# A change to a kernel

A Trainium2 kernel in raw Bass. Each change is traced through the code before it is run; then its result is given, and at the end why.

## The inputs

From the reference program:

~~~python
D_MODEL = 1024
BATCH = 1
SEQ = 512
DEPTH = 2
CHUNK = 64
N_MIXERS = 2
RET_HEADS = 4
RET_DK = D_MODEL // RET_HEADS
RET_DV = 2 * RET_DK
RET_QK = RET_HEADS * RET_DK
RET_VW = RET_HEADS * RET_DV
ROPE_BASE = 10000.0
ATT_HEADS = 16
ATT_DH = D_MODEL // ATT_HEADS
PAST_CHUNKS = 8
BAND_PAST = PAST_CHUNKS * CHUNK
BAND = (PAST_CHUNKS + 1) * CHUNK
MAX_REL = 256
REL_TABLE = MAX_REL + CHUNK
D_FF = 4 * D_MODEL
EPS = 1e-6
DEPTH_2 = 1
HEAD_DIM = 64
A_HEADS = 4
B_HEADS = 4
C_HEADS = 8
C_KV_HEADS = 2
A_W = A_HEADS * HEAD_DIM
B_W = B_HEADS * HEAD_DIM
C_QW = C_HEADS * HEAD_DIM
C_KVW = C_KV_HEADS * HEAD_DIM
N_BRANCH = 3
IN_SIZES = (A_W, A_W, A_W, B_W, B_W, B_W, B_HEADS, C_QW, C_KVW, C_KVW, D_MODEL, D_MODEL, D_MODEL)
IN_COLS = sum(IN_SIZES)
MOBA_BLOCK = 256
MOBA_TOPK = 3
Q_BLOCK = 128
WINDOW = 128
NUM_BUCKETS = 32
MAX_DISTANCE = 4096
D_FF_2 = 2816
CONV_WIDTH = 3
NEG = -1e30
SCALE = HEAD_DIM ** -0.5
_drawn_inputs = setup_inputs
def setup_inputs(seed=0):
    out = dict(first_inputs(seed))
    for name, value in second_inputs(seed + 1).items():
        if name != "x":
            out[name + "_2"] = value
    return out
def setup_inputs(seed=0):
    import zlib
    import numpy as np
    out = dict(_drawn_inputs(seed))
    spreads = {}
    factors = {'ret_gn_g': 4.621,
     'att_rel_bias': 23.024,
     'b_f_2': 22.136,
     'sinks_2': 7.701,
     'conv_b_2': 4.025,
     'mlp_norm_g': 4.037,
     'ln1_2': 3.106,
     'ln2_2': 3.851}
    for name, (base, spread) in spreads.items():
        noise = np.random.default_rng([zlib.crc32(name.encode()), seed]).standard_normal(out[name].shape)
        drawn = base * np.exp(spread * noise) if base else spread * noise
        out[name] = __import__('jax').numpy.asarray(drawn.astype(out[name].dtype))
    for name, factor in factors.items():
        out[name] = (out[name] * factor).astype(out[name].dtype)
    return out
~~~

## The kernel

This version passes the check below. Parts that the changes do not touch are left out, as marked.

~~~python
from contextlib import ExitStack
import numpy as np
import concourse.bass as bass
from concourse import mybir
F32 = mybir.dt.float32
F32R = mybir.dt.float32r
ALU = mybir.AluOpType
ACT = mybir.ActivationFunctionType
P = 128
S = 512
D = 1024
KT = D // P
TT = S // P
EPS = 1e-6
NEG = -1e30
HIGHEST = 3.4028235e38
UNIT = 1024
RING = 4
LEAD = 3
RH, RK, RV, CH = 4, 256, 512, 64
AH = 16
REL_MAX, REL_TABLE = 256, 320
BUCKETS, MAX_DISTANCE = 32, 4096
HEAD, WINDOW = 64, 128
FF2 = 2816
PAIRS = FF2 // P
PART_BETWEEN = (2, 4, 6)
GROUPS = [6, 6, 6, 4]
SCALE = HEAD ** -0.5
NORMS, BOTH = 7, 4
SUMMED = [0, 7, 14, 21, 28, 35, 42]
GN_ROWS = 4
ROW_OF = {0: 1, 1: GN_ROWS + 1, 2: GN_ROWS + 2, 3: GN_ROWS + 3, BOTH: GN_ROWS + 4, 5: GN_ROWS + 6, NORMS - 1: GN_ROWS + 7}
INVERTED = {0: 0, 1: 7, 2: 11, 3: 12, BOTH: 16, 5: 21, NORMS - 1: 22}
PAD = 112
STRIP = 640
C_MIX0, C_MLP0, C_MIX1, C_MLP1, C_FIN, C_LN1, C_LN2, C_LNF = [8 * n for n in range(8)]
C_BOTH = -1
C_GN = 64
C_CW = C_GN + RH * RV // P
C_CB = C_CW + 3 * 2 * PAIRS
N_COLS = C_CB + 2 * PAIRS
U_RET = 12 + 3 * 16 + 4
U_MLP = 64
U_ATT = 2 + 8 + 14 + 8
U_HEADS = 5 + 13
U_MERGE = 4 * KT
# ... lines 48 to 54 stand in the diff
T_AT, T_W = [0, 512, 896, 1152], [512, 384, 256, 128]
CP_AT, CP_W = [0, 128, 384, 640], [128, 256, 256, 256]
CT_AT, CT_W = [0, 256, 512, 768], [256, 256, 256, 128]
TURNED = [(5, 0), (6, 0), (7, 0), (6, 384)]
TURNED_WINDOW = [(5, 0), (5, 256), (6, 0), (6, 256)]
HYB_UNITS = {-1: 0, 0: 1, 1: 0, 2: 1, 3: 0, 4: 1, 5: 0, 6: 1, 7: 0, 9: 0, 11: 0}
QK_OF = [4, 4, 4, 4, 4, 2, 2, 2]
QK_LO = [0, 4, 8, 12, 16, 20, 22, 24]
QK_HI_OF = [6, 6, 6, 6, 6, 2, 2, 2]
QK_HI = [0, 6, 12, 18, 24, 30, 32, 34]
GATE_STEPS = {8: 0, 10: 1, 12: 2, 13: 3, 14: 4, 15: 5}
SINK_OF = [j + 4 * half for j in range(4) for half in range(2)]
WHOLE, HALVES = [(0, 1, 2, 3)], [(3, 2), (1, 0)]
PARTS = {"att": HALVES, "hyb": HALVES}
QUARTER, BLOCK = S // 2, UNIT // 2
B11, T1, B21, B22, T2, T3, T4 = range(7)
def nth_a11(n):
    return 5 * n + 1
def nth_s1(n):
    return 5 * n + 2 if n else 3
def nth_a12(n):
    return 5 * n + 3 if n else 4
def nth_s2(n):
    return 5 * n + 4 if n else 5
def nth_s3(n):
    return 5 * n + 5 if n else 2
S3_SLOT, A22_SLOT = [1, 7, 4, 4], [4, 1, 7, 7]
BIAS_BEFORE = 16 * (AH // 2)
BIAS_COUNT = [BIAS_BEFORE + n if n else None for n in
              [16 + 16 * (n // 2) for n in range(16)]]
class Lin:
    def __init__(self, b, a=0, i=None):
        self.b, self.a, self.i = b, a, i
    def __add__(self, n):
        return Lin(self.b + n, self.a, self.i)
    def __sub__(self, n):
        return self + -n
    def __mul__(self, n):
        return Lin(self.b * n, self.a * n, self.i)
    def __floordiv__(self, n):
        assert self.a % n == 0
        return Lin(self.b // n, self.a // n, self.i)
    def __mod__(self, n):
        assert self.a % n == 0
        return self.b % n
    def val(self):
        if not self.a or self.i is None:
            return self.b
        x = self.i if self.a == 1 else self.i * self.a
        return x + self.b if self.b else x
    def fold(self, m):
        return Lin(self.b % m, self.a, self.i)
    def positive(self):
        return self.b > 0 or bool(self.a)
def lin(x):
    return x if isinstance(x, Lin) else Lin(x)
def holder(sem):
    k = [0]
    def hold(eng, *waits):
        counts = [lin(count).val() for _, count in waits]
        counts = [c if isinstance(c, int) else eng.to_reg(c) for c in counts]
        if any(not isinstance(c, int) for c in counts):
            k[0] = k[0] % 16 + 1
# ... lines 118 to 141 left out
def build(nc, stream, x_t, cols, wf, f_bias, sinks, rel_pad, rel_2, c_rope, c_decay, c_sq, c_tri,
# ... lines 143 to 146 left out
    with ExitStack() as ctx:
# ... lines 148 to 171 left out
        colv = sb("colv", [P, N_COLS])
# ... lines 173 to 180 left out
        def col(n):
            n = lin(n)
            return colv[:, n.b:n.b + 1] if not n.a else colv[:, bass.ds(n.val(), 1)]
# ... lines 184 to 191 left out
        gains_2 = small[:, 5, 8:16]
# ... lines 193 to 202 left out
        x_landed = [sem(f"x_landed{j}") for j in range(KT)]
        cols_landed = sem("cols_landed")
# ... lines 205 to 227 left out
        gains_made = sem("gains_made")
# ... lines 229 to 370 left out
            a = (b != T1) * (b - T2 + 1) * QUARTER
            return tf[:, a:a + n * QUARTER]
        def block_at(slot):
            return wh_all[:, slot * BLOCK:(slot + 1) * BLOCK], wl_all[:, slot * BLOCK:(slot + 1) * BLOCK]
        def weights(u, row, k):
            return raw[:, (u + row) % RING, k * BLOCK:(k + 1) * BLOCK]
        pf = [arena[:, n * 1280:(n + 1) * 1280] for n in range(2)]
        af = [f_at(5), f_at(6)]
        bias = [f_at(7), f_at(8)]
        vf = arena[:, 9 * S:17 * S].rearrange("p (a t d) -> p a t d", a=8, t=TT)
        of = [f_at(9 + n) for n in range(KT)]
        sq2 = [f_at(9 + n) for n in range(4)]
        acc2 = f_at(13)
        def pair_tile(pair, a=0, b=P):
            if not pair.a:
                return arena[a:b, (9 + pair.b) * S:(10 + pair.b) * S]
            return arena[a:b, bass.ds((pair * S + 9 * S).val(), S)]
        def mf_at(c):
            return mf[:, c.b, :] if not c.a else arena[:, bass.ds((c * S + 9 * S).val(), S)]
        q_st, kh_st, kl_st = [r_at(0), r_at(1)], [r_at(2), r_at(3)], [r_at(4), r_at(5)]
        pt_h, pt_l = arena_r[:, 8 * S:8 * S + 1280], arena_r[:, 8 * S + 1280:8 * S + 2560]
        vs = r_at(13, 2).rearrange("p (t n) -> p t n", t=TT)
        ao_h = [r_at(15 + n) for n in range(KT)]
        ao_l = [r_at(23 + n) for n in range(6)] + [r_at(6 + n) for n in range(2)]
        hv = [r_at(13 + 2 * n, 2).rearrange("p (a n) -> p a n", a=4) for n in range(TT)]
        hc = r_at(21, 2).rearrange("p (a n) -> p a n", a=4)
        def two_heads(ap):
            return ap.rearrange("p (a d) -> p a d", d=HEAD)
        def shared_bank(t, tiles):
            return banks[(2, tiles % 2, (tiles + 1) % 2, 3)[t]]
        def value_hi(tile):
            return tile.rearrange("p a (h k d) -> p (a h) k d", h=2, k=2)[:, :, 0, :]
        def value_lo(tile):
            return tile.rearrange("p a (h k d) -> p (a h) k d", h=2, k=2)[:, :, 1, :]
        shared = arena_r[:, 6 * S:6 * S + KT * 2 * SHARED_W].rearrange("p (k b n) -> p k b n", k=KT, b=2)
        shared_hi, shared_lo = (shared[:, :, b, 0:P] for b in range(2))
        wf_hi, wf_lo = (shared[:, :, b, P:SHARED_W] for b in range(2))
        shared_part = [sq[:, t, 0:SHARED_W] for t in range(TT)]
        shared_sum = [sq[:, t, S // 2:S // 2 + SHARED_W] for t in range(TT)]
        f_sum = sq[:, :, S // 2 + P:S // 2 + SHARED_W]
        tri_sb, cum_sb = f_at(16), arena[0:4, 15 * S:16 * S]
        tri_r = r_at(23)
        oh = [r_at(n) for n in range(KT)]
        ol = [r_at(8 + n) for n in range(KT)]
        gf = [f_at(n) for n in range(3)]
        gate_0 = [sq[:, n, :] for n in range(4)] + [f_at(7), f_at(8)]
        mt = [f_at(3 + n) for n in range(4)]
        mf = arena[:, 9 * S:17 * S].rearrange("p (c n) -> p c n", c=KT)
        mg_h = [r_at(16 + n) for n in range(KT)]
        mg_l = [r_at(24 + n) for n in range(5)] + [x_hi[:, KT - 1, :], x_lo[:, KT - 1, :], r_at(2)]
        cz = [arena[:, n * 520:n * 520 + S + 2] for n in range(4)]
        cy = [f_at(5 + n) for n in range(4)]
        sf = [f_at(9), f_at(10)]
        sh_all = arena_r[:, 0:12 * S].rearrange("p (c n) -> p c n", c=12)
        sl_all = arena_r[:, 12 * S:24 * S].rearrange("p (c n) -> p c n", c=12)
        g_row = f_at(11, 2)
        tok = [[f_at(13 + 2 * n + half) for half in range(2)] for n in range(2)]
        tok_sum = [[small[:, 10, 2 * n + half:2 * n + half + 1] for half in range(2)] for n in range(2)]
        tok_part = [small[:, 10, 4 + n:5 + n] for n in range(2)]
        block = ctx.enter_context(nc.Block())
        @block.sync
        def _(sp):
# ... lines 433 to 441 stand in the diff
                for j in range(RING):
                    u = Lin(RING + j, RING, i)
                    wait(sp, lo_ready, u - (RING - 1))
                    sp.dma_start(raw[:, j, :], flat[bass.ds((u * P).val(), P), :]).then_inc(raw_landed[j], 16)
            for u in range(N_UNITS // RING * RING, N_UNITS):
                wait(sp, lo_ready, u - (RING - 1))
                sp.dma_start(raw[:, u % RING, :], flat[u * P:(u + 1) * P, :]).then_inc(raw_landed[u % RING], 16)
            by_feature = out[0:D * HALF].rearrange("(d n) -> d n", n=HALF)
            by_token = out[D * HALF:D * S].rearrange("(t d) -> t d", d=D)
            for m in range(KT // 2):
                wait(sp, out_ready, 2 * m + 2)
                rows = by_feature[2 * m * P:(2 * m + 2) * P, :]
                sp.dma_start(rows.rearrange("(a p) n -> p a n", p=P), h[:, 2 * m:2 * m + 2, 0:HALF]).then_inc(stored, 16)
            for n in range(2):
                wait(sp, tok_out_b, n + 1)
                sp.dma_start(by_token[n * P:n * P + P, S:2 * S], tok[n][1]).then_inc(stored, 16)
            sp.wait_ge(stored, 32 + 16 * KT)
        @block.tensor
        def _(pe):
            at = Place()
            def mm3(dst, left, right, start, stop, check=True):
                (lh, ll), (rh, rl) = left, right
                kw = {} if check else {"skip_group_check": True}
                pe.matmul(dst, lh, rh, start=start, stop=False, **kw)
                pe.matmul(dst, lh, rl, start=False, stop=False, **kw)
                return pe.matmul(dst, ll, rh, start=False, stop=stop, **kw)
            def xs(k):
                return x_hi[:, k, :], x_lo[:, k, :]
            def w_at(slot, a, b):
                return w_hi[:, slot, a:b], w_lo[:, slot, a:b]
            def proj(src=xs, n=KT, first=None, hooks={}, bank=None, apart=0):
                slot = at.u % RING
                wait(pe, lo_ready, at.u + 1)
                rotating = bank is None
                if rotating:
                    bank = banks[at.t % 2]
                    wait(pe, tile_read, at.t - 1 - apart)
                for k in range(n):
                    if k in hooks:
                        hooks[k]()
                    if first:
                        for s, base in first:
                            wait(pe, s, lin(base) + (k + 1))
                    m = mm3(bank[:, :], w_at(slot, k * P, k * P + P), src(k), k == 0, k == n - 1)
                m.then_inc(products_done, 1)
                at.step(1, 1 if rotating else 0)
            def first_tokens(kk):
                slot = at.u % RING
                wait(pe, hi_ready, at.u + 1)
                for k in range(2):
                    j, cols_k = 2 * kk + k, slice(k * S, k * S + S)
                    def part(xk, wk, start, stop):
                        for t in range(TT):
                            m = pe.matmul(banks[4 + t][:, :], xk[:, j, t * P:t * P + P], wk[:, slot, cols_k],
                                          start=start, stop=stop)
                        return m
                    wait(pe, xh_ready, j + 1)
                    part(x_hi, w_hi, j == 0, False)
                    if kk == 0:
                        wait(pe, lo_ready, at.u + 1)
                        part(x_hi, w_lo, False, False)
                    wait(pe, xl_ready, j + 1)
# ... lines 504 to 639 left out
            for _ in range(WARM):
# ... lines 641 to 942 left out
                            (sh_all[:, c, 0:HALF], sl_all[:, c, 0:HALF]), k == 0, k == 3)
                m.then_inc(products_done, 1)
                at.pe, at.t = at.pe + 1, at.t + 1
            token_tile(0, 0)
            wait(pe, tile_read, t0 + 6)
            residual(1)
            token_tile(0, 1, {1: sum_half})
            token_tile(1, 0)
            token_tile(1, 1)
            at.u = at.u + 4
            assert at.u.b == N_UNITS
        @block.scalar
        def _(act):
            hold = holder(xh_ready)
            at = Place()
            next_split_made = [False]
            def split(ahead=LEAD, freed=None):
                if next_split_made[0]:
                    next_split_made[0] = False
                    return
                u = at.u + ahead
                if u.a == 0 and u.b >= N_UNITS:
                    return
                wait(act, raw_landed[u % RING], (u // RING + 1) * 16)
                wait(act, products_done, at.pe if freed is None else freed)
                if u.a == 0 and u.b == U_SHARED:
                    by_tile = raw[:, u % RING, :].rearrange("p (k n) -> p k n", k=KT)
                    act.activation(shared_hi, by_tile, ACT.Copy).then_inc(hi_ready, 1)
                    return
                act.activation(w_hi[:, u % RING, :], raw[:, u % RING, :], ACT.Copy).then_inc(hi_ready, 1)
            def gain_of(gain, j):
                return gains_2[:, j:j + 1] if gain == C_BOTH else col(gain + j)
            def hi_of(j, gain, ready, count):
                wait(act, ready, count)
                act.activation(x_hi[:, j, :], h[:, j, :], ACT.Copy, scale=gain_of(gain, j)).then_inc(xh_ready, 1)
            def hi_and_square(q, n, j, gain, ready, count):
                hi_of(j, gain, ready, count)
                if j >= 4:
                    wait(act, acc_sum, SUMMED[n] + max(1, j - 4))
                act.activation(sq[:, j % 4, :], h[:, j, :], ACT.Square).then_inc(sq_ready, 1)
                if n == BOTH:
                    if j >= 4:
                        wait(act, sum2, max(1, j - 4))
                    act.activation(sq2[j % 4], h[:, j, :], ACT.Square, scale=col(C_FIN + j)).then_inc(sq2_ready, 1)
            def square_only(n, j, ready, count):
                wait(act, ready, count)
                if j >= 4:
                    wait(act, acc_sum, SUMMED[n] + max(1, j - 4))
                act.activation(sq[:, j % 4, :], h[:, j, :], ACT.Square).then_inc(sq_ready, 1)
            def sum_his(n):
                if n:
                    split()
                    next_split_made[0] = True
                wait(act, acc_sum, SUMMED[n + 1])
                act.activation(row_h, acc[:, :], ACT.Copy).then_inc(row_hi, 1)
                if n == BOTH:
                    wait(act, sum2, 8)
                    act.activation(row2_h, acc2, ACT.Copy).then_inc(row_hi, 1)
            def root_row(n):
                wait(act, row_done, ROW_OF[n])
                dst = rbc[:, :] if n != BOTH else r_first
                act.activation(dst, banks[3][:, :], ACT.Sqrt, bias=eps_col, scale=1.0 / D).then_inc(row_root, 1)
# ... lines 1005 to 1013 stand in the diff
            act.wait_ge(cols_landed, 16)
            hi_of(0, C_MIX0, x_landed[0], 16)
            square_only(0, 0, x_landed[0], 16)
            for j in range(1, KT):
# ... lines 1018 to 1023 stand in the diff
                for c in range(2):
                    wait(act, rope_ready, hd * 4 + (2 * x + c + 1))
                    act.activation(rqk_h[2 * x + c], qkf[c], ACT.Copy).then_inc(rope_hi, 1)
            def y_his(hd, cs=range(4), last=False):
                for c in cs:
                    wait(act, y_ready, hd * 4 + (c + 1))
                    act.activation(y_home(last)[0][c], oc[c], ACT.Copy).then_inc(y_hi, 1)
            def value_splits(n):
                for _ in range(n):
                    split()
                    at.step(1, 0)
            def gate(hd, c):
                wait(act, tile_read, at.t)
                act.activation(sg[c], sg[c], ACT.Silu).then_inc(gate_ready, 1)
            def ret_head(hd, first, last=False):
                if first:
                    value_splits(1)
                    sum_his(0)
                    value_splits(1)
                split()
                if first:
                    root_row(0)
                at.step()
                split()
                if not first:
                    wait(act, row_done, hd + 1)
                    act.activation(acc[:, :], banks[2][:, :], ACT.Sqrt, bias=eps_col, scale=1.0 / RV)\
                        .then_inc(row_root, 1)
                at.step()
                rope_his(hd, 0)
                split()
                at.step()
                split()
                if not first:
                    y_his(hd - 1)
                at.step()
                rope_his(hd, 1)
                value_splits(2 if first else 4)
                wait(act, products_done, at.pe)
                if first:
                    act.wait_ge(rcol_ready, 1)
                for t in range(TT):
                    act.activation(sq[:, t, :], banks[4 + t][:, :], ACT.Copy, scale=rcol[:, t:t + 1],
                                   accum_out=v_sum[:, t:t + 1]).then_inc(v_scaled, 1)
                def centred_hi(t):
                    wait(act, v_mean, hd * 4 + (t + 1))
                    act.activation(rv_h[t], sq[:, t, :], ACT.Identity, bias=v_neg[:, t:t + 1]).then_inc(v_hi, 1)
                if not first:
                    for n in range(2 if last else 4):
                        split()
                        at.step(2, 2)
                        for t in ((2 * n, 2 * n + 1) if last else (n,)):
                            centred_hi(t)
                if first:
                    centred_hi(0)
                else:
                    split()
                for j in range(4):
                    wait(act, ret_p, hd * 4 + (j + 1))
                    act.activation(rp_h[:, T_AT[j]:T_AT[j] + T_W[j]], pf_ret[:, T_AT[j]:T_AT[j] + T_W[j]],
                                   ACT.Copy).then_inc(ret_p_hi, 1)
                    if first and j < 3:
# ... lines 1086 to 1124 left out
            def last_tiles(q, n, gain, per_unit, final=False):
                for j in range(KT):
# ... lines 1127 to 1130 left out
                    if final:
                        square_only(n, j, tile_read, at.t)
# ... lines 1133 to 1326 left out
            act.wait_ge(gains_made, 1)
# ... lines 1328 to 1512 left out
        def _(dve):
# ... lines 1514 to 1521 left out
                if u.a == 0 and u.b >= N_UNITS:
                    return
                wait(dve, hi_ready, u + 1)
                s = u % RING
                if u.a == 0 and u.b == U_SHARED:
                    by_tile = raw[:, s, :].rearrange("p (k n) -> p k n", k=KT)
                    dve.tensor_tensor(shared_lo, by_tile, f32(shared_hi), ALU.subtract).then_inc(lo_ready, 1)
                    return
                dve.tensor_tensor(w_lo[:, s, :], raw[:, s, :], f32(w_hi[:, s, :]), ALU.subtract).then_inc(lo_ready, 1)
            def x_lo_of(q, j, gain):
                wait(dve, xh_ready, 8 * q + j + 1)
                g = gains_2[:, j:j + 1] if gain == C_BOTH else col(gain + j)
                dve.scalar_tensor_tensor(x_lo[:, j, :], h[:, j, :], g, f32(x_hi[:, j, :]),
                                         ALU.mult, ALU.subtract).then_inc(xl_ready, 1)
            def sum_los(n):
                split()
                next_split_made[0] = True
                if n == BOTH:
                    wait(dve, acc_sum, SUMMED[n + 1])
                    wait(dve, sum2, 7)
                    dve.scalar_tensor_tensor(acc2, acc[:, :], EPS, acc2, ALU.mult, ALU.add).then_inc(sum2, 1)
                wait(dve, row_hi, ROW_OF[n])
                dve.tensor_tensor(row_l, acc[:, :], f32(row_h), ALU.subtract).then_inc(row_lo, 1)
                if n == BOTH:
                    wait(dve, row_hi, ROW_OF[n] + 1)
                    dve.tensor_tensor(row2_l, acc2, f32(row2_h), ALU.subtract).then_inc(row_lo, 1)
            def invert(n, k=None):
                wait(dve, row_root, ROW_OF[n] + (n == BOTH))
                part = rbc[:, :] if k is None else rbc[:, k * P:k * P + P]
                dve.reciprocal(part, part).then_inc(row_inverse, 1)
            def columns_of(n):
                wait(dve, row_inverse, INVERTED[n] + 1)
                for t in range(TT):
                    m = dve.tensor_tensor_reduce(acc[:, t * P:t * P + P], rbc[:, t * P:t * P + P], ident[:, :], 1.0, 0.0,
                                                 ALU.mult, ALU.add, rcol[:, t:t + 1])
                m.then_inc(rcol_ready, 1)
            def make_diag(r, high, low, of, k):
                n = r.shape[1]
                eye = ident[:, :].unsqueeze(1).broadcast_to([P, n, P])
                r_hi, r_lo = rp_hi[:, 0:n], rp_lo[:, 0:n]
                dve.tensor_copy(r_hi.bitcast(F32R), r).then_inc(of, 1)
                dve.tensor_tensor(high, eye, r.unsqueeze(2).broadcast_to([P, n, P]), ALU.mult)
                wait(dve, of, lin(k) * 2 - 1)
                dve.tensor_tensor(r_lo, r, r_hi, ALU.subtract).then_inc(of, 1)
                wait(dve, of, lin(k) * 2)
                return dve.tensor_tensor(low, eye, r_lo.unsqueeze(2).broadcast_to([P, n, P]), ALU.mult)
            def scaled(dst, n_bank=None):
                wait(dve, products_done, at.pe)
                bank = banks[(at.t - 1) % 2 if n_bank is None else n_bank]
                return dve.tensor_tensor(dst, bank[:, :], rbc[:, :], ALU.mult)
            def add_tile(j, bank=None):
                wait(dve, products_done, at.pe)
                src = banks[(at.t - 1) % 2 if bank is None else bank]
                dve.tensor_tensor(h[:, j, :], src[:, :], h[:, j, :], ALU.add).then_inc(tile_read, 1)
            def sum_square(k):
                wait(dve, sq_ready, k + 2)
                if k:
                    dve.wait_ge(acc_sum, k)
                dve.tensor_tensor(acc[:, :], acc[:, :] if k else sq[:, 0, :], sq[:, (k + 1) % 4, :], ALU.add)\
                    .then_inc(acc_sum, 1)
            dve.memset(eps_col, EPS)
            dve.memset(eps_2, EPS * EPS)
            dve.memset(ones[:, :], 1.0).then_inc(consts_made, 1)
            for j in range(KT):
# ... lines 1586 to 1599 stand in the diff
            def y_scale(hd, c):
                scale = banks[2] if hd.b == RH - 1 else acc
                dve.scalar_tensor_tensor(oc[c], oc[c], col(hd * 4 + (C_GN + c)), scale[:, :],
                                         ALU.mult, ALU.mult).then_inc(y_scaled, 1)
            def y_gate(hd, c):
                wait(dve, y_scaled, hd * 4 + (c + 1))
                dve.tensor_tensor(oc[c], oc[c], sg[c], ALU.mult).then_inc(y_ready, 1)
            def y_low(hd, c):
                yh, yl = y_home(True)
                wait(dve, y_hi, hd * 4 + (c + 1))
                dve.tensor_tensor(yl[c], oc[c], f32(yh[c]), ALU.subtract).then_inc(y_lo, 1)
            def gn_invert(hd, k):
                wait(dve, row_root, hd + 2)
                half = acc[:, k * HALF:(k + 1) * HALF]
                dve.reciprocal(half, half).then_inc(row_inverse, 1)
            def y_of(hd):
                wait(dve, row_inverse, hd * 2 + 3)
                y_scale(hd, 0)
                y_scale(hd, 1)
                wait(dve, gate_ready, hd * 4 + 4)
                y_gate(hd, 0)
                y_scale(hd, 2)
                y_gate(hd, 1)
                y_scale(hd, 3)
                y_gate(hd, 2)
                y_gate(hd, 3)
            def value_splits(n):
                for _ in range(n):
                    split()
                    at.step(1, 0)
            def rotate(hd, x, part, first=False):
                wait(dve, products_done, at.pe)
                src = banks[2 + part if first and x else (at.t - 1) % 2][:, :]
                if part == 0:
                    dve.tensor_tensor(rt[0], src, cosr, ALU.mult)
                    dve.tensor_tensor(rt[1], src, sinr, ALU.mult).then_inc(tile_read, 1)
                    return
                dve.tensor_tensor(rt[2], src, sinr, ALU.mult)
                dve.tensor_tensor(rt[3], src, cosr, ALU.mult).then_inc(tile_read, 1)
                wait(dve, rope_lo, hd * 4 + 2 * x)
                wait(dve, tile_read, at.t)
                dve.tensor_tensor(qkf[0], rt[0], rt[2], ALU.subtract).then_inc(rope_ready, 1)
                dve.tensor_tensor(qkf[1], rt[1], rt[3], ALU.add).then_inc(rope_ready, 1)
            def out_tile(j):
                at.pe, at.t = at.pe + 1, at.t + 1
                add_tile(j)
            def ret_head(hd, first, last=False):
                if first:
                    sum_los(0)
                    dve.tensor_copy(strip_sb[:, 0:512], banks[2][0:12, 0:512]).then_inc(strip_copied, 1)
                    value_splits(2)
                    invert(0)
                else:
                    split()
                if first:
                    dve.wait_ge(stored, 32)
                    wait(dve, row_inverse, INVERTED[0] + 1)
                    dve.tensor_tensor(cosr, cosr, rbc[:, :], ALU.mult)
                    dve.tensor_tensor(sinr, sinr, rbc[:, :], ALU.mult).then_inc(tables_made, 1)
                    dve.wait_ge(tables_made, 1)
                    dve.wait_ge(masks_ready, 1)
                at.step()
# ... lines 1662 to 1684 left out
                for t in range(TT):
                    wait(dve, v_scaled, hd * 4 + (t + 1))
                    dve.tensor_scalar(v_neg[:, t:t + 1], v_sum[:, t:t + 1], -1.0 / RV, None, ALU.mult).then_inc(v_mean, 1)
# ... lines 1688 to 1702 left out
                for j, (b, o) in enumerate([(2, 0), (3, 0), (narrow, 0), (narrow, 256)]):
                    wait(dve, ret_scores, hd * 4 + (j + 1 if j != 2 else 4))
                    dve.tensor_tensor(pf_ret[:, T_AT[j]:T_AT[j] + T_W[j]], banks[b][:, o:o + T_W[j]],
                                      decay[:, 0:T_W[j]], ALU.mult).then_inc(ret_p, 1)
# ... lines 1707 to 1713 left out
                for c in range(4):
                    split()
                    if c == 3:
                        if last:
                            wait(dve, gn_done, 1)
                            dve.tensor_scalar(gn_ms, banks[3][:, 0:4], 1.0 / RV, EPS, ALU.mult, ALU.add)\
# ... lines 1720 to 1758 left out
            def norm_h(j):
                dve.scalar_tensor_tensor(h[:, j, :], h[:, j, :], col(C_FIN + j), r_first, ALU.mult, ALU.mult)\
# ... lines 1761 to 1937 left out
            def mlp(n, g):
# ... lines 1939 to 1949 left out
                for j in range(KT):
# ... lines 1951 to 1954 left out
                    dve.scalar_tensor_tensor(uf[j % 2], zf[j % 2], 0.0, zf[j % 2], ALU.max, ALU.mult)\
# ... lines 1956 to 1999 left out
            def qk_tile(sm, n, split_before):
                wait(dve, sm.qk_lo, split_before)
                wait(dve, products_done, at.pe)
                dve.scalar_tensor_tensor(af[n], banks[(at.t - 1) % 2][:, :], (SCALE, 1.0)[n], rbc[:, :],
                                         ALU.mult, ALU.mult).then_inc(tile_read, 1)
# ... lines 2005 to 2124 left out
            for t in range(TT):
                wait(dve, hyb_vh, t + 1)
                dve.scalar_tensor_tensor(value_lo(hv[t]), two_heads(banks[4 + t][:, :]), rcol[:, t:t + 1],
                                         f32(value_hi(hv[t])), ALU.mult, ALU.subtract).then_inc(hyb_vl, 1)
            dve.wait_ge(small_in, 48)
            dve.tensor_scalar(nsink, sink_b, -1.0, None, ALU.mult).then_inc(sink_ready, 1)
            split()
            for t in range(TT):
                dve.wait_ge(shared_low, t + 1)
                dve.scalar_tensor_tensor(shared_sum[t], shared_bank(t, at.t.b)[:, 0:SHARED_W], rcol[:, t:t + 1],
                                         shared_part[t], ALU.mult, ALU.add)\
# ... lines 2136 to 2145 left out
            for s in range(-1, 17):
# ... lines 2147 to 2188 left out
                if s == -1:
# ... lines 2190 to 2193 left out
                    dve.scalar_tensor_tensor(fn, fl, -1.0, fl, ALU.mult, ALU.min).then_inc(f_step, 1)
# ... lines 2195 to 2209 left out
            def gates(c, between=None):
                for g, b in enumerate((0, 1, 5)):
# ... lines 2212 to 2214 left out
                    dve.tensor_tensor(gf[g], banks[b][:, :], rbc[:, :], ALU.mult).then_inc(gate_read, 1)
                    if between:
                        between(g)
            def branches(c, gate):
# ... lines 2219 to 2222 left out
                for g in range(3):
                    wait(dve, gate_sig, c * 3 + (g + 1))
                    b = 5 + g if c.b == 1 and not c.a else 2 + g
                    dve.tensor_tensor(mt[g], banks[b][:, :], gate[g], ALU.mult).then_inc(branch_read, 1)
# ... lines 2227 to 2260 left out
            def taps(pair, n):
# ... lines 2262 to 2264 left out
                dve.scalar_tensor_tensor(y, z[:, 1:S + 1], col(k + (C_CW + 2 * PAIRS)), y, ALU.mult, ALU.add)\
                    .then_inc(conv_1, 1)
                wait(dve, conv_1, pair * 2 + (n + 1))
                dve.scalar_tensor_tensor(y, z[:, 0:S], col(k + C_CW), y, ALU.mult, ALU.add).then_inc(conv_2, 1)
            def product(pair):
# ... lines 2270 to 2272 left out
                dve.tensor_tensor(sf[par], cy[2 * par], cy[2 * par + 1], ALU.mult).then_inc(s_ready, 1)
# ... lines 2274 to 2309 left out
            at.pe, at.t = at.pe + 1, at.t + 1
            add_tile(0)
            los(Lin(PAIRS - 1))
            split()
            at.u = at.u + 1
            for j in range(1, KT):
                split()
                at.step()
                add_tile(j)
            def add_half(j):
                at.pe, at.t = at.pe + 1, at.t + 1
                wait(dve, products_done, at.pe)
                dve.tensor_tensor(h[:, j, 0:HALF], banks[4 + j % 4][:, 0:HALF], h[:, j, 0:HALF], ALU.add)\
                    .then_inc(tile_read, 1)
            def half_lo():
                wait(dve, row_hi, ROW_OF[NORMS - 1])
                dve.tensor_tensor(row_l[:, 0:HALF], acc[:, 0:HALF], f32(row_h[:, 0:HALF]), ALU.subtract)\
                    .then_inc(row_lo, 1)
            def invert_half():
                wait(dve, row_root, ROW_OF[NORMS - 1])
                dve.reciprocal(rbc[:, 0:HALF], rbc[:, 0:HALF]).then_inc(row_inverse, 1)
            def finish_half(js):
                wait(dve, row_inverse, INVERTED[NORMS - 1] + 1)
                for j in js:
                    dve.scalar_tensor_tensor(h[:, j, 0:HALF], h[:, j, 0:HALF], col(C_LNF + j), rbc[:, 0:HALF],
                                             ALU.mult, ALU.mult).then_inc(out_ready, 1)
            def token_gain(n):
                wait(dve, products_done, at.pe + 1)
                dve.tensor_tensor(tok[n][0], banks[4 * n][:, :], g_row[:, 0:S], ALU.mult).then_inc(tok_y, 1)
                at.pe = at.pe + 2
            def token_mean(n):
                wait(dve, tok_square, 2 * n + 1)
                dve.tensor_scalar(tok_part[n], tok_sum[n][0], 1.0 / D, EPS, ALU.mult, ALU.add).then_inc(tok_mean, 1)
                wait(dve, tok_square, 2 * n + 2)
                wait(dve, tok_mean, 2 * n + 1)
                dve.scalar_tensor_tensor(ms[:, 2 + n:3 + n], tok_sum[n][1], 1.0 / D, tok_part[n], ALU.mult, ALU.add)\
                    .then_inc(tok_mean, 1)
            def token_out(n):
                wait(dve, sd_ready, n + 1)
                dve.reciprocal(rcol[:, 2 + n:3 + n], sd[:, 2 + n:3 + n]).then_inc(rcol_ready, 1)
                wait(dve, rcol_ready, 3 + (n + 1))
                dve.scalar_tensor_tensor(tok[n][1], banks[4 * n + 1][:, :], rcol[:, 2 + n:3 + n], g_row[:, S:2 * S],
                                         ALU.mult, ALU.mult).then_inc(tok_out_b, 1)
            split()
            at.u = at.u + 4
            for j in range(KT):
                add_half(j)
            half_lo()
            dve.wait_ge(small_in, 80)
            token_gain(0)
            invert_half()
            finish_half(range(0, 4))
            token_mean(0)
            finish_half(range(4, 6))
            token_out(0)
            token_gain(1)
            finish_half(range(6, KT))
            token_mean(1)
            token_out(1)
        @block.gpsimd
        def _(pool):
            hold = holder(xh_ready)
# ... lines 2372 to 2377 stand in the diff
            pool.tensor_copy(rel_h, rel_sb[:, :]).then_inc(strip_split, 1)
            pool.tensor_copy(onehot_r, onehot_sb).then_inc(strip_split, 1)
            pool.wait_ge(strip_split, 1)
            pool.tensor_tensor(rel_l, rel_sb[:, :], f32(rel_h), ALU.subtract).then_inc(strip_split, 1)
            def sum_squares(n):
                wait(pool, sq_ready, 8 * n + 2)
                pool.tensor_tensor(acc[:, :], sq[:, 0, :], sq[:, 1, :], ALU.add).then_inc(acc_sum, 1)
                for k in range(1, 7):
                    wait(pool, acc_sum, SUMMED[n] + k)
                    wait(pool, sq_ready, 8 * n + k + 2)
                    pool.tensor_tensor(acc[:, :], acc[:, :], sq[:, (k + 1) % 4, :], ALU.add).then_inc(acc_sum, 1)
            def sum_both():
                for k in range(7):
                    if k:
                        wait(pool, acc_sum, SUMMED[BOTH] + k)
                    wait(pool, sq_ready, 8 * BOTH + k + 2)
                    pool.tensor_tensor(acc[:, :], acc[:, :] if k else sq[:, 0, :], sq[:, (k + 1) % 4, :], ALU.add)\
                        .then_inc(acc_sum, 1)
                    wait(pool, sum2, k)
                    wait(pool, sq2_ready, k + 2)
                    pool.tensor_tensor(acc2, acc2 if k else sq2[0], sq2[(k + 1) % 4], ALU.add).then_inc(sum2, 1)
            wait(pool, acc_sum, SUMMED[1])
            pool.dma_start(decay, c_decay[0:P, :]).then_inc(decay_landed, 16)
            pool.dma_start(wf_raw[:, :, :], wf).then_inc(small_in, 16)
            pool.dma_start(fb_b, f_bias.partition_broadcast(P)).then_inc(small_in, 16)
            pool.dma_start(sink_b, sinks.partition_broadcast(P)).then_inc(small_in, 16)
            pool.wait_ge(strip_copied, 2)
            pool.dma_start(strip_once, strip_sb).then_inc(strip_saved, 16)
            def y_los(hd):
                yh, yl = y_home(False)
                for c in range(4):
                    wait(pool, y_hi, hd * 4 + (c + 1))
                    pool.tensor_tensor(yl[c], oc[c], f32(yh[c]), ALU.subtract).then_inc(y_lo, 1)
            def ret_head(hd, first):
                if not first:
                    wait(pool, ret_p, hd * 4)
                    pool.dma_start(decay, c_decay[bass.ds((hd * P).val(), P), :]).then_inc(decay_landed, 16)
                for n in range(4):
                    if n == 2 and not first:
                        y_los(hd - 1)
                    wait(pool, rope_hi, hd * 4 + (n + 1))
                    pool.tensor_tensor(rqk_l[n], qkf[n % 2], f32(rqk_h[n]), ALU.subtract).then_inc(rope_lo, 1)
                for j in range(TT if not first else 0):
                    a, w = T_AT[j], T_W[j]
                    wait(pool, ret_p_hi, hd * 4 + (j + 1))
                    pool.tensor_tensor(rp_l[:, a:a + w], pf_ret[:, a:a + w], f32(rp_h[:, a:a + w]), ALU.subtract)\
                        .then_inc(ret_p_lo, 1)
                wait(pool, gn_sq, hd * 4 + 2)
                pool.tensor_tensor(acc[:, :], sq[:, 0, :], sq[:, 1, :], ALU.add).then_inc(gn_sum, 1)
                for c in (2, 3):
                    wait(pool, gn_sq, hd * 4 + (c + 1))
                    wait(pool, gn_sum, hd * 3 + (c - 1))
                    pool.tensor_tensor(acc[:, :], acc[:, :], sq[:, c, :], ALU.add).then_inc(gn_sum, 1)
            ret_head(Lin(0), True)
            with pool.Fori(0, RH - 1) as i:
                ret_head(Lin(1, 1, i), False)
            sum_squares(1)
            pool.wait_ge(strip_saved, 16)
            def mlp(n, g0, between=None):
                ready = g0 // 3 * 10
                pool.memset(arena[:, 9 * S:17 * S], 0.0).then_inc(sums_ready, 1)
                pool.wait_ge(row_inverse, INVERTED[n] + 4)
                pool.tensor_tensor(acc[:, :], rbc[:, :], rbc[:, :], ALU.mult).then_inc(sums_ready, 1)
# ... lines 2441 to 2445 left out
                for j in range(KT):
                    pool.tensor_tensor(down_sum[j], down_sum[j], acc[:, :], ALU.mult).then_inc(sums_ready, 1)
# ... lines 2448 to 2451 left out
            def normalise(sm, hd, par, window=False):
                inverted = 8 * len(sm.parts) + hd - 8 if window else hd * len(sm.parts)
                for n, part in enumerate(WHOLE if window else sm.parts):
                    hold(pool, (sm.rinv, inverted + (n + 1)))
                    for t in part:
                        a, w = (CP_AT[t], CP_W[t]) if window else (P_AT[t], P_W[t])
                        pool.tensor_scalar(pf[par][:, a:a + w], pf[par][:, a:a + w], rinv[par][:, t:t + 1], 1.0,
                                           ALU.mult, ALU.mult).then_inc(sm.probs, 1)
# ... lines 2460 to 2638 left out
def kernel(**inputs):
# ... lines 2640 to 2643 left out
    arrays = {
        "stream": units(a),
        "x_t": a["x"][0].T,
        "cols": np.concatenate([columns(v) for v in (
# ... lines 2648 to 2674 left out
~~~

## The check

Each version is built for the chip and then run in the instruction-level simulator with its race detector on. The run must end, and the outputs must be finite and agree with the reference within bounds. A version can fail by a data race, a semaphore race, a deadlock, NaN or inf, wrong values, a read of memory that it has not written, or a refusal by the build. The simulator fills memory that was never written with NaN and refuses most reads of bytes that still belong to an earlier tile. The race detector takes semaphore waits and drains, with what follows from them, as order. Queue order serves between TensorE's matmuls and transposes, except in the row-tile case below; on another engine it does not order a compute instruction's write after an earlier compute instruction's read, whatever the distance. It also counts as data races, when nothing orders them, two engines on one PSUM bank and 32-partition quadrant, reads included; two matmuls from different row tiles of one tiling mode into one bank and quadrant; and two Pool instructions in which different Q7 cores both read or both write the same 16 partitions, the cores being counted from each operand's start partition. A wait on an engine's compute instruction covers its earlier compute instructions. Most reads of SBUF or PSUM bytes last written under another tensor's name are refused, padding included.

## Change 1, to the kernel above

~~~diff
--- before.py
+++ after.py
@@ -48,7 +48,7 @@
 U_WO = KT
 U_GLU = 2 * PAIRS + 3 * KT + KT // 2
 HALF = S // 2
-WARM = 16
+WARM = 13
 N_UNITS = U_RET + U_MLP + U_ATT + U_MLP + U_HEADS + U_MERGE + U_WO + U_GLU
 U_SHARED, SHARED_W = U_RET + U_MLP + U_ATT + U_MLP + 6, P + 4
 P_AT, P_W = [0, 128, 384, 768], [128, 256, 384, 512]
@@ -433,9 +433,8 @@
             flat = stream.rearrange("u p n -> (u p) n")
             for u in range(RING):
                 sp.dma_start(raw[:, u, :], flat[u * P:(u + 1) * P, :]).then_inc(raw_landed[u], 16)
-                if u < 3:
-                    for j in (2 * u + 2, 2 * u + 3):
-                        sp.dma_start(h[:, j, :], x_t[j * P:(j + 1) * P, :]).then_inc(x_landed[j], 16)
+                for j in ((1, 2), (3, 4), (5, 6), (7,))[u]:
+                    sp.dma_start(h[:, j, :], x_t[j * P:(j + 1) * P, :]).then_inc(x_landed[j], 16)
             sp.dma_start(cosr, c_rope[0]).then_inc(stored, 16)
             sp.dma_start(sinr, c_rope[1]).then_inc(stored, 16)
             with sp.Fori(0, N_UNITS // RING - 1) as i:
@@ -1005,9 +1004,9 @@
                 if n == BOTH:
                     wait(act, row_done, ROW_OF[n] + 1)
                     act.activation(rbc[:, :], banks[2][:, :], ACT.Sqrt, bias=eps_2, scale=1.0 / D).then_inc(row_root, 1)
-            act.dma_start(colv[:, :], cols).then_inc(cols_landed, 16)
-            for j in range(2):
-                act.dma_start(h[:, j, :], x_t[j * P:(j + 1) * P, :]).then_inc(x_landed[j], 16)
+            act.dma_start(h[:, 0, :], x_t[0:P, :]).then_inc(x_landed[0], 16)
+            act.dma_start(colv[:, 0:KT], cols[:, 0:KT]).then_inc(cols_landed, 16)
+            act.dma_start(colv[:, KT:N_COLS], cols[:, KT:N_COLS]).then_inc(cols_landed, 16)
             act.wait_ge(consts_made, 1)
             act.activation(ones_r[:, :], ones[:, :], ACT.Copy).then_inc(consts_made, 1)
             split(0)
@@ -1018,6 +1017,7 @@
                 hi_and_square(0, 0, j, C_MIX0, x_landed[j], 16)
                 if j in (2, 4):
                     split(j // 2)
+            act.wait_ge(cols_landed, 32)
             act.wait_ge(squares_landed, 32)
             act.activation(sqr[:, :, :], masks_sb, ACT.Copy).then_inc(masks_ready, 1)
             def rope_his(hd, x):
@@ -1586,14 +1586,16 @@
                 if j == 0:
                     split(0)
                     dve.wait_ge(cols_landed, 16)
-                    dve.tensor_tensor(gains_2, colv[:, C_FIN:C_FIN + KT], colv[:, C_LN1:C_LN1 + KT], ALU.mult)\
-                        .then_inc(gains_made, 1)
                 dve.wait_ge(x_landed[j], 16)
                 x_lo_of(0, j, C_MIX0)
                 if j in (2, 4):
                     split(j // 2)
                 if j >= 2:
                     sum_square(j - 2)
+                if j == 3:
+                    dve.wait_ge(cols_landed, 32)
+                    dve.tensor_tensor(gains_2, colv[:, C_FIN:C_FIN + KT], colv[:, C_LN1:C_LN1 + KT], ALU.mult)\
+                        .then_inc(gains_made, 1)
             sum_square(KT - 2)
             dve.wait_ge(strip_made, 1)
             dve.tensor_copy(strip_sb[:, 512:640], banks[3][0:12, 0:128]).then_inc(strip_copied, 1)
@@ -2372,6 +2374,7 @@
             pool.dma_start(onehot_sb, c_onehot).then_inc(strip_in, 16)
             pool.dma_start(rel_sb[0:BUCKETS, :], rel_2).then_inc(strip_in, 16)
             pool.dma_start(rel_sb[BUCKETS:BUCKETS + 2, :], c_masked).then_inc(strip_in, 16)
+            pool.wait_ge(x_landed[0], 16)
             pool.dma_start(ident[:, :], c_sq[0]).then_inc(squares_landed, 16)
             pool.dma_start(masks_sb, c_sq.rearrange("m p n -> p m n")).then_inc(squares_landed, 16)
             pool.wait_ge(strip_in, 48)
~~~

### Trace

1. Diff, hunk by hunk.
- `WARM` goes from 16 to 13, the trip count of `for _ in range(WARM):` on TensorE.
- SP queue: the `x_t` loads interleaved with the `raw` loads become j = (1,2), (3,4), (5,6), (7) for u = 0..3; `h[:, j, :]`, `x_landed[j]`.
- ACT queue: `h[:, 0, :]` goes first; the single `colv` load becomes two, columns 0:8 and 8:`N_COLS`, each with `.then_inc(cols_landed, 16)`; the load of j = 1 leaves ACT.
- ACT: `act.wait_ge(cols_landed, 32)` is added after the j loop.
- VectorE: the `gains_2` product moves from j == 0 to the end of j == 3, behind `dve.wait_ge(cols_landed, 32)`.
- Pool: `pool.wait_ge(x_landed[0], 16)` is added before the two `squares_landed` loads.

2. `WARM`. The body of the loop is left out. The printed lines show no constant derived from `WARM`, and no increment in the loop can be seen, so nothing printed contradicts 13. This place stays undecided but without a visible fault.

3. Input loads. Before: ACT loaded j = 0, 1 and SP loaded j = 2..7 (u = 0: 2,3; u = 1: 4,5; u = 2: 6,7). After: ACT loads 0; SP loads 1,2 at u = 0, 3,4 at u = 1, 5,6 at u = 2, 7 at u = 3. Each j from 0 to 7 is loaded exactly once. Each has its own semaphore `x_landed[j]`, which one DMA takes to 16, so `wait(act, x_landed[j], 16)` means that tile's complete landing. The tuple has four entries and `RING` is 4, so the index stays inside.

4. Pool wait. `x_landed[0]` is raised only by the ACT queue's first instruction, which waits for nothing. Can Pool block ACT or VectorE in a ring? Pool's loads feed `squares_landed`, awaited with 32 by ACT, which has issued `h[:, 0, :]` long before. The strip loads precede the new wait on Pool. No cycle arises; the wait ends as soon as one independent DMA lands.

5. Column ranges of `colv`. `C_MIX0` = 0, and `col(gain + j)` for j = 0..7 reads columns 0..7, exactly the first piece `colv[:, 0:KT]`. `C_FIN` = 32 and `C_LN1` = 40, so `gains_2` reads columns 32..47, in the second piece. The two pieces cover 0:`N_COLS` without overlap. Shapes match on both sides, `[128, 8]` and the remainder.

6. What does each early reader wait for? ACT has `act.wait_ge(cols_landed, 16)` and then `hi_of(0, C_MIX0, x_landed[0], 16)`, which reads `col(0)` as scale. VectorE at j == 0 has `dve.wait_ge(cols_landed, 16)` and then `x_lo_of(0, 0, C_MIX0)`, which reads the same column. Before the change a single DMA raised the semaphore, so its final value was 16 and 16 meant all landed. Now its final value is 32, and both DMAs are issued back to back from ACT with no wait between them.

7. Can 16 be reached without the first piece having landed? The first piece spans 128 partitions, so it runs on 16 SDMA engines, each adding 1 when its own share is in. The second does likewise. The count at any moment is the sum of both. One schedule: 15 engines finish the first piece, one is late, and one engine that is ahead has also finished its share of the second; the sum is 15 + 1 = 16 while eight partitions of columns 0..7 are still unwritten. The Trainium skill's DMA page describes this case: when two DMAs in flight share a semaphore, a wait for the first's count can be filled by the second's early completions, and completion is not FIFO per issuing engine. Queue order on ACT therefore does not rescue it.

8. Does another line close it? `x_landed[0]` is raised by a different DMA, the one on `h[:, 0, :]`, issued before the first `colv` piece. A strongly ordered increment covers earlier writes from its SDMA engine, and this DMA is earlier, so it says nothing about the pieces behind it. On ACT, `consts_made` and `split(0)` concern VectorE's memset and `raw`; on VectorE, `split(0)` follows `hi_ready`. None names the first piece's completion. The wait for 16 therefore is one that either DMA's increments can satisfy, twice, on ACT and on VectorE.

9. Comparison with the other shared counters: `squares_landed` takes two loads and is awaited at 32; `strip_in` is awaited at 48 after its loads; `stored` takes `cosr` and `sinr` and is awaited at 32. Those printed waits are for the full sum of what is in flight. Only the new `cols_landed` 16 is a partial sum with both in flight.

10. The new waits for 32. ACT's and VectorE's `cols_landed` 32 equal the sum of both pieces, so later readers on those engines (`y_scale` with `C_GN`, `norm_h`) are ordered. At j == 3 VectorE has passed `sum_square(1)`; the wait hangs on a DMA already issued, so it ends. `gains_made` is still raised once, and `act.wait_ge(gains_made, 1)` comes much later. `gains_2` is read only for `C_BOTH`, after that point. `gains_2` has two SBUF inputs from the same tensor at the same partition, which is unchanged.

11. Weighing. Loads, ranges, moved product and Pool wait hold. The partial wait is present on every schedule as a wait that different increments can meet, and it is reached near the start of ACT and VectorE. The same gap also leaves the read of `colv[:, 0:1]` unordered against its DMA write, but that data race follows from the ambiguous wait itself. The forecast is a semaphore race on `cols_landed`, with a data race as the next likeliest report.

Verdict before the run: it fails with a semaphore race (chance of passing: 7 in 100).

### Result

The version failed with a semaphore race.

~~~text
SemaphoreRace: Activation (I-9606) waits for semaphore $108 cols_landed >= 16, which can be met by Activation (I-9599) (incremented it to 16) and also by Activation (I-9600) (incremented it to 32): on hardware the wait may pass after either.
~~~

## Trying a fix

Step 7 found this fault: I-9599 and I-9600 are the two `colv` loads, and either can meet `cols_landed` >= 16. A repair must order the second load's increments after the first's; issuing it behind ACT's existing wait also cures VectorE's wait, without another semaphore.

~~~diff
--- before.py
+++ after.py
@@ -1007,9 +1007,9 @@
             act.dma_start(h[:, 0, :], x_t[0:P, :]).then_inc(x_landed[0], 16)
             act.dma_start(colv[:, 0:KT], cols[:, 0:KT]).then_inc(cols_landed, 16)
-            act.dma_start(colv[:, KT:N_COLS], cols[:, KT:N_COLS]).then_inc(cols_landed, 16)
             act.wait_ge(consts_made, 1)
             act.activation(ones_r[:, :], ones[:, :], ACT.Copy).then_inc(consts_made, 1)
             split(0)
             act.wait_ge(cols_landed, 16)
+            act.dma_start(colv[:, KT:N_COLS], cols[:, KT:N_COLS]).then_inc(cols_landed, 16)
             hi_of(0, C_MIX0, x_landed[0], 16)
             square_only(0, 0, x_landed[0], 16)
~~~

The second load now starts only after the first has raised `cols_landed` to 16, so its increments follow all those that both waits for 16 count. Both waits for 32 still receive the full sum. VectorE's wait at j == 3 now depends on ACT passing `split(0)`, whose printed needs are a raw load and an initial product count, so no ring is visible. The remaining risk is a left-out reader of `colv` or the `WARM` loop. Chance of passing: 88 in 100.

The patched version passed the check.

The run confirms the repair in the check; the patched version was not run on a chip. It cures the fault for ACT and VectorE with one moved line. The try's "must" was too strict: a second semaphore, or waits for the full 32 at both places, would also remove the ambiguous wait. It gives up having both `colv` loads in flight together: the second is now issued behind `consts_made`, `split(0)` and the first load's completion. No other printed place needs mending. The other hunks of the change were not tested alone.

## Why change 1 failed

The rule comes from the message and from the Trainium skill's DMA page: engines finish a DMA independently, so two in flight on one semaphore can fill a wait meant for the first. Before the change one DMA alone raised `cols_landed`, so 16 was its full count. A chip could be harmed too: `hi_of(0, ...)` could read column 0 of `colv` before all its partitions had landed (not run).

The trace in hindsight. The forecast was right, and by the true cause. Steps 6 and 7 decided it, and both hold. Step 2 rested on the left-out `WARM` loop body; the patched version keeps 13, which settles that doubt for the check. Step 11's unordered read of `colv[:, 0:1]` went with the ambiguous wait: in the patched version 16 can come only from the first load. The load order, column ranges, moved `gains_2` product and Pool wait passed together in that version, none of them tested alone.

To carry over. When several DMAs raise one semaphore, as when one load is split in two, check every wait on it: a wait for the first one's 16 while both are in flight does not show that the first one landed. Wait for the full sum, give the DMAs different semaphores, or issue the second only after a wait for the first.
